# A change to a kernel

A Trainium2 kernel in Tile. Each change is traced through the code before it is run; then its result is given, and at the end why.

## The inputs

From the reference program:

~~~python
D_MODEL = 1024
BATCH = 1
SEQ = 2048
DEPTH = 1
W_RWKV = D_MODEL // 2
HD_RWKV = 64
H_RWKV = W_RWKV // HD_RWKV
LORA_DECAY = 32
LORA_ICLR = 32
LORA_GATE = 96
GN_EPS = 64e-5
W_GLA = D_MODEL - W_RWKV
DV_GLA = 128
H_GLA = W_GLA // DV_GLA
DK_GLA = DV_GLA // 2
LORA_GK = 16
GK_NORMALIZER = 16.0
GLA_CHUNK = 64
GLA_EPS = 1e-5
D_FF = ((8 * D_MODEL // 3 + 255) // 256) * 256
RMS_EPS = 1e-6
RWKV_SPLITS = (W_RWKV, W_RWKV, W_RWKV, LORA_DECAY, LORA_ICLR, LORA_GATE)
GLA_SPLITS = (H_GLA * DK_GLA, H_GLA * DK_GLA, W_GLA, W_GLA, LORA_GK)
D_RWKV_IN = sum(RWKV_SPLITS)
D_GLA_IN = sum(GLA_SPLITS)
D_IN = D_RWKV_IN + D_GLA_IN
kernel_name = "hymba_rwkv7_gla_swiglu"
_first_inputs = setup_inputs
_narrow_inputs = setup_inputs
~~~

The reference program's inputs, by name, type and shape:

~~~text
x: float32 [1, 2048, 1024]
rms1_g: float32 [1, 1024]
w_in: float32 [1, 1024, 3248]
mu_shift: float32 [1, 1696]
decay_base: float32 [1, 512]
decay_up: float32 [1, 32, 512]
iclr_base: float32 [1, 512]
iclr_up: float32 [1, 32, 512]
gate_up: float32 [1, 96, 512]
k_k: float32 [1, 512]
k_a: float32 [1, 512]
r_k: float32 [1, 8, 64]
lnx_w: float32 [1, 512]
lnx_b: float32 [1, 512]
gk_up: float32 [1, 16, 256]
gk_bias: float32 [1, 256]
gla_norm_g: float32 [1, 128]
w_out: float32 [1, 1024, 1024]
rms2_g: float32 [1, 1024]
ffn_gate: float32 [1, 1024, 2816]
ffn_up: float32 [1, 1024, 2816]
ffn_down: float32 [1, 2816, 1024]
final_g: float32 [1024]
~~~

## The kernel

This version passes the check below. Parts that the changes do not touch are left out, as marked.

~~~python
from contextlib import ExitStack
import heapq
import itertools
import math
import numpy as np
import concourse.bass as bass
import concourse.tile as tile
from concourse import mybir
F32 = mybir.dt.float32
F32R = mybir.dt.float32r
BF16 = mybir.dt.bfloat16
I32 = mybir.dt.int32
AF = mybir.ActivationFunctionType
ALU = mybir.AluOpType
PSUM = bass.MemoryType.PSUM
DRAM = bass.MemoryType.DRAM
D = 1024
KT = D // 128
D_FF = 2816
NF = D_FF // 128
BLK = 512
NCH = BLK // 64
NPR = BLK // 128
HP = 4
NZ = 26
CDEC = math.exp(-0.5)
RMS_EPS = 1e-6
GN_EPS = 64e-5
GLA_EPS = 1e-5
ZR, ZK, ZV, ZL, ZG, ZQ, ZKG, ZVG, ZOG = 0, 4, 8, 12, 13, 14, 16, 18, 22
V_MU, V_DB, V_IB, V_KK, V_KA, V_RK, V_LW, V_LB, V_GB, V_NG, V_G1 = 0, 14, 18, 22, 26, 30, 34, 38, 42, 44, 45
NV = 53
C_ID, C_MS, C_MI, C_CA, C_SEL, C_ONE, C_CEN, C_DEL = 0, 128, 192, 256, 384, 386, 514, 642
NC_ = 642 + 256
def const_block():
# ... lines 36 to 39 left out
    c[:, C_MS:C_MS + 64] = (p % 64)[:, None] < t[None, :]
    c[:, C_MI:C_MI + 64] = (p % 64)[:, None] <= t[None, :]
    same = (p // 64)[:, None] == (p // 64)[None, :]
    c[:, C_CA:C_CA + 128] = same & (p[:, None] <= p[None, :])
    c[:, C_SEL:C_SEL + 2] = (p // 64)[:, None] == np.arange(2)[None, :]
    c[:, C_ONE:C_ONE + 128] = same
    c[:, C_CEN:C_CEN + 128] = np.eye(128) - same / 64.0
# ... lines 47 to 49 left out
    c[:, C_DEL:C_DEL + 256] = d.reshape(128, 256)
    return c
class K:
    def __init__(self, tc, T, ins, out, mix_out=None):
        self.tc, self.nc, self.T, self.I, self.out = tc, tc.nc, T, ins, out
        self.mix_out = mix_out
    def build(self):
        tc, nc = self.tc, self.nc
        with ExitStack() as ctx:
            self.dram = ctx.enter_context(tc.tile_pool(name="dram", bufs=1, space=DRAM))
            self.mix = self.mix_out if self.mix_out is not None else \
                self.dram.tile([self.T // 128, 128, KT, 128], F32, name="mix")
            self.small = ctx.enter_context(tc.tile_pool(name="small", bufs=2))
            self.base = ctx.enter_context(tc.tile_pool(name="base", bufs=1))
            self.ident = self.base.tile([128, 128], F32, name="ident")
            nc.sync.dma_start(out=self.ident, in_=self.I["cst"][:, C_ID:C_ID + 128])
            with ExitStack() as a:
                self.phase_a(a)
            with ExitStack() as b:
                self.phase_b(b)
    def rsqrt(self, x, n, name, keep=None):
        nc = self.nc
        y = (keep or self.small).tile([128, n], F32, name=name + "_y", bufs=8 if keep else 2)
        t = self.small.tile([128, n], F32, name=name + "_t")
        nc.vector.tensor_scalar(out=y.bitcast(I32), in0=x.bitcast(I32), scalar1=1, scalar2=None,
                                op0=ALU.arith_shift_right)
        nc.vector.tensor_scalar(out=y.bitcast(I32), in0=y.bitcast(I32), scalar1=-1.0,
                                scalar2=float(0x5F3759DF), op0=ALU.mult, op1=ALU.add)
        for _ in range(3):
            nc.vector.tensor_tensor(out=t, in0=y, in1=y, op=ALU.mult)
            nc.vector.scalar_tensor_tensor(out=t, in0=t, scalar=-0.5, in1=x, op0=ALU.mult, op1=ALU.mult)
            nc.vector.scalar_tensor_tensor(out=y, in0=t, scalar=1.5, in1=y, op0=ALU.add, op1=ALU.mult)
        return y
    def row_scale(self, x, pool, tag, bufs, keep=None):
        nc = self.nc
        ss = self.small.tile([128, 2], F32, name="rn_ss")
        junk = pool.tile([128, 512], F32, name="rn_sq", tag=tag, bufs=bufs)
        for i in range(2):
            nc.scalar.activation(out=junk, in_=x[:, i * 512:i * 512 + 512], func=AF.Square, accum_out=ss[:, i:i + 1])
        s1 = self.small.tile([128, 1], F32, name="rn_s1")
        nc.vector.tensor_tensor(out=s1, in0=ss[:, 0:1], in1=ss[:, 1:2], op=ALU.add)
        nc.vector.tensor_scalar(out=s1, in0=s1, scalar1=1.0 / D, scalar2=RMS_EPS, op0=ALU.mult, op1=ALU.add)
        return self.rsqrt(s1, 1, "rn", keep)
    def to_channels(self, xs, g, nhi, nlo, j, pool, tag, bufs):
        nc = self.nc
        for half in range(KT // 4):
            ps = pool.tile([128, 4, 128], F32, name="tch", tag=tag, bufs=bufs)
            for k in range(4):
                kk = half * 4 + k
                nc.tensor.transpose(out=ps[:, k, :], in_=xs[:, kk * 128:(kk + 1) * 128], identity=self.ident)
            for k in range(4):
                kk = half * 4 + k
                h = nhi[:, kk, j * 128:(j + 1) * 128]
                l = nlo[:, kk, j * 128:(j + 1) * 128]
                nc.scalar.activation(out=h, in_=ps[:, k, :], func=AF.Copy, scale=g[:, kk:kk + 1])
                nc.vector.scalar_tensor_tensor(out=l, in0=ps[:, k, :], scalar=g[:, kk:kk + 1], in1=h.bitcast(F32),
                                               op0=ALU.mult, op1=ALU.subtract)
    def phase_a(self, ctx):
        tc, nc, I = self.tc, self.nc, self.I
        self.ca = ca = ctx.enter_context(tc.tile_pool(name="ca", bufs=1))
        self.s = ctx.enter_context(tc.tile_pool(name="s", bufs=2))
        self.pp = ctx.enter_context(tc.tile_pool(name="pp", bufs=1, space=PSUM))
        cst = ca.tile([128, NC_ - 128], F32, name="cst")
        nc.sync.dma_start(out=cst, in_=I["cst"][:, 128:])
        cv = lambda a, n: cst[:, a - 128:a - 128 + n]
        self.ms, self.mi, self.cau = cv(C_MS, 64), cv(C_MI, 64), cv(C_CA, 128)
        self.sel, self.one, self.cen = cv(C_SEL, 2), cv(C_ONE, 128), cv(C_CEN, 128)
        self.dlt = cv(C_DEL, 256)
        self.scn = ca.tile([128, NCH, 64], BF16, name="scn")
        nc.gpsimd.memset(self.scn, 1.0)
        nc.gpsimd.memset(self.scn[:, :, 0:1], 0.0)
        self.scn = self.scn.rearrange("p c t -> p (c t)")
        self.vec = vec = ca.tile([128, NV], F32, name="vec")
        nc.sync.dma_start(out=vec, in_=I["vec"])
        self.om = ca.tile([128, 14], F32, name="om")
        nc.vector.tensor_scalar(out=self.om, in0=vec[:, V_MU:V_MU + 14], scalar1=-1.0, scalar2=1.0,
                                op0=ALU.mult, op1=ALU.add)
        self.hv = ca.tile([128, NV], F32, name="hv")
        nc.vector.tensor_scalar(out=self.hv, in0=vec, scalar1=0.5, scalar2=None, op0=ALU.mult)
        self.oka = ca.tile([128, 4], F32, name="oka")
        nc.vector.tensor_scalar(out=self.oka, in0=self.hv[:, V_KA:V_KA + 4], scalar1=-1.0, scalar2=1.0,
                                op0=ALU.mult, op1=ALU.add)
        def stack(name, n, order):
            raw = self.s.tile([96, n], F32, name="wst_raw", tag="ta", bufs=5)
            for i in range(3):
                nc.sync.dma_start(out=raw[32 * i:32 * i + 32, :], in_=I[name])
            w = ca.tile([96, n], F32R, name="w_" + name)
            nc.scalar.copy(out=w, in_=raw)
            lo = slice(32 * order, 32 * order + 32)
            nc.vector.tensor_tensor(out=w[lo, :], in0=raw[lo, :], in1=w[lo, :].bitcast(F32), op=ALU.subtract)
            return w
        self.wd_s = stack("dup", 512, 1)
        self.wa_s = stack("iup", 512, 1)
        self.wgk_s = stack("gkup", 256, 2)
        self.wg = ca.tile([96, 512], F32, name="wg")
        nc.sync.dma_start(out=self.wg, in_=I["gup"])
        self.cr = ca.tile([128, 14], F32, name="cr")
        nc.gpsimd.memset(self.cr, 0.0)
        self.S = []
        for hp in range(HP):
            pair = [ca.tile([128, 128], F32, name=f"S{hp}_{i}") for i in range(2)]
            for t in pair:
                nc.gpsimd.memset(t, 0.0)
            self.S.append(pair)
        self.SG = []
        for j in range(2):
            t = ca.tile([128, 128], F32, name=f"SG{j}")
            nc.gpsimd.memset(t, 0.0)
            self.SG.append(t)
        self.Pm = []
        for i in range(2):
            t = ca.tile([128, NCH, 65], F32, name=f"Pm{i}")
            nc.gpsimd.memset(t[:, :, 0:1], 1.0)
            self.Pm.append(t)
        self.rkv, self.ab, self.gla, self.lo = {}, {}, {}, {}
        self.run()
    def run(self):
# ... lines 167 to 172 left out
        waiting = {}
        while q:
# ... lines 175 to 179 left out
            if isinstance(r, str):
                if r in self.done:
                    heapq.heappush(q, (max(t, self.done[r]), i, name, gen))
                else:
                    waiting.setdefault(r, []).append((t, i, name, gen))
            elif isinstance(r, tuple):
                self.done[r[0]] = t
# ... lines 187 to 193 left out
    def some(gen, n):
        while n:
            r = next(gen)
            if isinstance(r, float):
                n -= 1
            yield r
    def streams(self):
        nb = self.T // BLK
# ... lines 202 to 217 left out
        def sa():
            for b in range(nb):
                for hp in range(HP):
                    yield from self.stage_a(b, hp)
        def sa2():
            for b in range(nb):
                for hp in range(HP):
                    yield from self.stage_a2(b, hp)
        def sb():
            for b in range(nb):
                for hp in range(HP):
                    yield from self.stage_b(b, hp)
        def sg():
            for b in range(nb):
                for j in range(2):
                    yield from self.gmix(b, j)
        return [("b", sb()), ("a2", sa2()), ("a", sa()), ("g", sg()), ("z", zs())]
    def nstat(self, b):
        nc = self.nc
        rs = []
        for j in range(NPR):
            x = self.s.tile([128, D], F32, name="x", tag="b4", bufs=3)
            r0 = b * BLK + j * 128
            nc.sync.dma_start(out=x, in_=self.I["x"][r0:r0 + 128, :])
            rs.append(self.row_scale(x, self.pp, "ma", 2, self.s))
            yield 0.0
        self.lo["rs", b] = rs
    def nprep(self, b):
        nc = self.nc
        nh, nl = [], []
        rs = self.lo["rs", b]
        xb = self.I["x"][b * BLK:(b + 1) * BLK, :].rearrange("(j p) d -> p j d", p=128)
        for kp in range(KT // 2):
            x = self.s.tile([128, NPR, 256], F32, name="xk", tag="b4", bufs=3)
            nc.sync.dma_start(out=x, in_=xb[:, :, kp * 256:(kp + 1) * 256])
            for j in range(NPR):
                nc.vector.tensor_scalar(out=x[:, j, :], in0=x[:, j, :], scalar1=rs[j], scalar2=None, op0=ALU.mult)
            for i in range(2):
                k = kp * 2 + i
                ps = self.ma("tch", [128, BLK])
                for j in range(NPR):
                    nc.tensor.transpose(out=ps[:, j * 128:(j + 1) * 128], in_=x[:, j, i * 128:(i + 1) * 128],
                                        identity=self.ident)
                h = self.s.tile([128, BLK], F32R, name="nh", bufs=8)
                l = self.s.tile([128, BLK], F32R, name="nl", bufs=8)
                g = self.vec[:, V_G1 + k:V_G1 + k + 1]
                nc.scalar.activation(out=h, in_=ps, func=AF.Copy, scale=g)
                nc.vector.scalar_tensor_tensor(out=l, in0=ps, scalar=g, in1=h.bitcast(F32),
                                               op0=ALU.mult, op1=ALU.subtract)
                nh.append(h)
                nl.append(l)
            yield 0.5
        self.nh, self.nl = nh, nl
    def ma(self, name, shape):
        return self.pp.tile(shape, F32, name=name, tag="ma", bufs=2)
    def mb(self, name, shape):
        return self.pp.tile(shape, F32, name=name, tag="mb", bufs=2)
    def tz(self, name):
        return self.s.tile([128, BLK], F32, name=name, tag="tz", bufs=3)
    def ta(self, name):
        return self.s.tile([128, BLK], F32, name=name, tag="ta", bufs=5)
    def tb(self, name):
        return self.s.tile([128, BLK], F32, name=name, tag="tb", bufs=2)
    def tg(self, name):
        return self.s.tile([128, BLK], F32, name=name, tag="tg", bufs=2)
    def zmm(self, ct):
        nc = self.nc
        raw = self.s.tile([128, KT, 128], F32, name="w_raw", bufs=1)
        nc.sync.dma_start(out=raw, in_=self.I["win"][ct].rearrange("p (k c) -> p k c", k=KT))
        whi = self.s.tile([128, KT, 128], F32R, name="w_hi", bufs=2)
        wlo = self.s.tile([128, KT, 128], F32R, name="w_lo", bufs=2)
        nc.scalar.copy(out=whi, in_=raw)
        nc.gpsimd.tensor_tensor(out=wlo, in0=raw, in1=whi.bitcast(F32), op=ALU.subtract)
        ps = self.pp.tile([128, BLK], F32, name="zd", bufs=2)
# ... lines 292 to 296 left out
    def shift(self, ps, i, rows=128):
        nc = self.nc
        sh = self.s.tile([128, BLK + 1], F32, name="sh", bufs=1)
        nc.gpsimd.tensor_copy(out=sh[0:rows, 0:1], in_=self.cr[0:rows, i:i + 1])
        nc.scalar.activation(out=sh[0:rows, 1:], in_=ps[0:rows], func=AF.Copy,
                             scale=self.vec[0:rows, V_MU + i:V_MU + i + 1])
        nc.gpsimd.tensor_copy(out=self.cr[0:rows, i:i + 1], in_=sh[0:rows, BLK:BLK + 1])
        return sh
    def shifted(self, ps, i, o, rows=128):
        sh = self.shift(ps, i, rows)
        self.nc.vector.scalar_tensor_tensor(out=o[0:rows], in0=ps[0:rows], scalar=self.om[0:rows, i:i + 1],
                                            in1=sh[0:rows, 0:BLK], op0=ALU.mult, op1=ALU.add)
        return o
    ZT = 9.0
    def lora_l(self, b):
        nc = self.nc
        ps = self.zmm(ZL)
# ... lines 314 to 316 left out
        self.lo["dw", b] = self.s.tile([96, BLK], F32R, name="dw", bufs=1)
        self.lo["da", b] = self.s.tile([96, BLK], F32R, name="da", bufs=1)
        self.lo["dg", b] = self.s.tile([96, BLK], F32R, name="dg", bufs=1)
        for src, dst, same, lo in ((th[0:32], self.lo["dw", b], 0, 2), (t1[32:64], self.lo["da", b], 1, 2), (t1[64:96], self.lo["dg", b], 2, 1)):
# ... lines 321 to 326 left out
    def lora_g(self, b):
        nc = self.nc
        ps = self.zmm(ZG)
        t2 = self.shifted(ps, 13, self.tz("lor"), rows=96)
        self.lo["sg", b] = self.s.tile([96, BLK], F32, name="sg", bufs=1)
        nc.scalar.activation(out=self.lo["sg", b], in_=t2[0:96], func=AF.Tanh, scale=0.5)
        nc.vector.tensor_scalar(out=self.lo["sg", b], in0=self.lo["sg", b], scalar1=0.5, scalar2=0.5, op0=ALU.mult, op1=ALU.add)
        yield self.ZT
        yield (f"g{b}",)
    def rz(self, b, hp):
        nc = self.nc
        k = self.shifted(self.zmm(ZK + hp), 4 + hp, self.s.tile([128, BLK], F32, name="k", bufs=2))
        yield self.ZT
        r = self.shifted(self.zmm(ZR + hp), hp, self.s.tile([128, BLK], F32, name="r", bufs=2))
        yield self.ZT
        ps = self.zmm(ZV + hp)
        sh = self.shift(ps, 8 + hp)
        v = self.s.tile([128, NPR, 2, 64], F32, name="v", bufs=2)
# ... lines 345 to 354 left out
    def stage_a(self, b, hp):
# ... lines 356 to 363 left out
        hs = slice(hp * 128, (hp + 1) * 128)
# ... lines 365 to 368 left out
        nc.tensor.matmul(out=u, lhsT=self.wd_s[:, hs], rhs=self.lo["dw", b], start=True, stop=True)
# ... lines 370 to 372 left out
        nc.tensor.matmul(out=u, lhsT=self.wa_s[:, hs], rhs=self.lo["da", b], start=True, stop=True)
# ... lines 374 to 382 left out
        kk = self.ta("kk")
# ... lines 384 to 391 left out
        rin = self.small.tile([128, NPR, 2], F32, name="rin")
# ... lines 393 to 412 left out
        bk = s.tile([128, NPR, 4, 64], F32, name="bk", tag="b4", bufs=3)
        nc.vector.tensor_tensor(out=bk[:, :, 0:4:3, :], in0=p4(bh), in1=p4(pinv), op=ALU.mult)
        nc.vector.tensor_tensor(out=bk[:, :, 1:3, :], in0=p4(k2), in1=p4(pinv), op=ALU.mult)
        ar = s.tile([128, 2, BLK], F32, name="ar", bufs=2)
# ... lines 417 to 419 left out
        e = s.tile([128, 2, NCH, 64], F32, name="e", bufs=2)
        ra = []
        ar3 = ar.rearrange("p y (c t) -> p y c t", t=64)
        bkc = lambda c: bk[:, c // 2, (c % 2) * 2:(c % 2) * 2 + 2, :].rearrange("p x t -> p (x t)")
        for g in range(NCH // 4):
            rg = s.tile([128, 2, 4, 64], F32, name="ra", bufs=4)
# ... lines 426 to 438 left out
        bkt = []
        for g in range(2):
# ... lines 441 to 443 left out
            t = s.tile([128, 4, 128], F32, name="bkt", bufs=3)
# ... lines 445 to 451 left out
        uv = []
        for g in range(2):
            t = s.tile([128, 2, 2, 128], F32, name="uv", bufs=3)
# ... lines 455 to 464 left out
        bv = s.tile([128, BLK], F32, name="bv", bufs=2)
# ... lines 466 to 471 left out
    def stage_a2(self, b, hp):
        nc, s = self.nc, self.s
        yield f"a1{b}.{hp}"
        Pm, ar, e, ra, bkt, uv, bv = self.ab.pop((b, hp))
        R = s.tile([128, NPR, 2, 2, 64], F32, name="R", bufs=2)
# ... lines 477 to 479 left out
        nc.scalar.copy(out=R[:, :, 0].rearrange("p a h d -> p a (h d)"), in_=atp)
        ln = s.tile([128, 32, 32], F32, name="ln", bufs=1)
# ... lines 482 to 493 left out
        nc.scalar.copy(out=R[:, :, 1], in_=upp)
        lm = s.tile([128, 32, 8], F32, name="lm", bufs=1)
        nc.gpsimd.tensor_copy(out=lm, in_=self.dlt.rearrange("p (k i) -> p k i", i=8))
        lt = s.tile([128, 32, 8], F32, name="lt", bufs=1)
# ... lines 498 to 504 left out
        ui = s.tile([128, 8, 32], F32, name="ui", bufs=1)
        nc.vector.transpose(out=ui.rearrange("p a (i x) -> p i x a", x=4), in_=lm.rearrange("p k i -> p i k"))
        yield 0.5
        X = R
# ... lines 509 to 511 left out
        def each(ps, g, f):
            for i in range(2):
                for h in range(2):
                    for par in range(2):
                        f(ps, i, 2 * g + i, h, par)
# ... lines 517 to 544 left out
        wt = s.tile([128, BLK], F32, name="wt", bufs=1)
        nc.scalar.copy(out=wt, in_=wtp.rearrange("p a t -> p (a t)"))
# ... lines 547 to 549 left out
    def stage_b(self, b, hp):
        nc, s = self.nc, self.s
        yield f"a2{b}.{hp}"
        Pm, ar, ra, bkt, uv, X, wt, bv = self.ab.pop((b, hp))
        col = lambda base: self.vec[:, base + hp:base + hp + 1]
        hs = slice(hp * 128, (hp + 1) * 128)
        yp = self.pp.tile([128, NPR, 128], F32, name="yp", bufs=1)
        S = self.S[hp]
        for c in range(NCH):
# ... lines 559 to 562 left out
            ch = self.pp.tile([128, 2, 128], F32, name="ch", bufs=1)
# ... lines 564 to 566 left out
            st = s.tile([128, 128], F32, name="st", bufs=1)
# ... lines 568 to 580 left out
        va = self.small.tile([128, 2 * NPR], F32, name="va")
# ... lines 582 to 584 left out
        rs = self.rsqrt(va, 2 * NPR, "gn")
# ... lines 586 to 598 left out
        nc.tensor.matmul(out=gp, lhsT=self.wg[:, hs], rhs=self.lo["sg", b], start=True, stop=True)
# ... lines 600 to 604 left out
    def store_mix(self, b, k, m):
        t0 = b * NPR
        self.nc.sync.dma_start(out=self.mix[t0:t0 + NPR, :, k, :].rearrange("j p c -> p j c"),
                               in_=m.rearrange("p (j c) -> p j c", c=128))
    def glaz(self, b, j):
# ... lines 610 to 612 left out
        nc.tensor.matmul(out=u, lhsT=self.wgk_s[:, j * 128:(j + 1) * 128], rhs=self.lo["dg", b], start=True, stop=True)
# ... lines 614 to 625 left out
        pc = self.small.tile([128, NCH], F32, name="gpc", bufs=2)
        nc.gpsimd.tensor_copy(out=pc.unsqueeze(2), in_=c3(eb)[:, :, 63:64])
        ps = self.zmm(ZQ + j)
        q = s.tile([128, BLK], F32, name="gq", bufs=1)
        nc.vector.scalar_tensor_tensor(out=q, in0=ps, scalar=0.125, in1=eb, op0=ALU.mult, op1=ALU.mult)
        yield self.ZT
        ps = self.zmm(ZKG + j)
        k = s.tile([128, BLK], F32, name="gkk", bufs=1)
        nc.vector.tensor_tensor(out=k, in0=ps, in1=m, op=ALU.mult)
        yield self.ZT
        V = s.tile([128, 2, NPR, 128], F32, name="gV", bufs=1)
# ... lines 637 to 647 left out
        for h in range(2):
            ps = self.zmm(ZOG + 2 * j + h)
            so = s.tile([128, BLK], F32, name="gso", bufs=2)
# ... lines 651 to 655 left out
    def gmix(self, b, jj):
# ... lines 657 to 659 left out
        SG = self.SG[jj]
        kp = self.mb("gkp", [128, NPR, 128])
# ... lines 662 to 664 left out
        nc.scalar.copy(out=kt, in_=kp)
# ... lines 666 to 674 left out
        SS = s.tile([128, NCH, 128], F32, name="gss", bufs=1)
        nc.gpsimd.tensor_copy(out=SS[:, 0, :], in_=SG)
        yield 3.0
        for c in range(NCH):
            st = s.tile([128, 128], F32, name="gst", bufs=1)
# ... lines 680 to 684 left out
        for h in range(2):
# ... lines 686 to 701 left out
            yield 3.0
            sq = self.tg("gsq")
            nc.scalar.activation(out=sq, in_=op.rearrange("p a v -> p (a v)"), func=AF.Square)
            va = self.small.tile([128, NPR], F32, name="gva")
            nc.vector.tensor_reduce(out=va, in_=sq.rearrange("p (a v) -> p a v", v=128), op=ALU.add,
                                    axis=mybir.AxisListType.X)
            nc.vector.tensor_scalar(out=va, in0=va, scalar1=1.0 / 128, scalar2=GLA_EPS, op0=ALU.mult, op1=ALU.add)
            rs = self.rsqrt(va, NPR, "gr")
            yield 3.0
            on = self.tg("gon")
            nc.vector.tensor_tensor(out=on.rearrange("p (a v) -> p a v", v=128), in0=op,
                                    in1=rs.unsqueeze(2).to_broadcast([128, NPR, 128]), op=ALU.mult)
            otp = self.mb("gotp", [128, BLK])
            for i in range(NPR):
                nc.tensor.transpose(out=otp[:, i * 128:(i + 1) * 128], in_=on[:, i * 128:(i + 1) * 128],
                                    identity=self.ident)
            yield 2.0
            yield f"go{b}.{jj}.{h}"
            so = self.gla.pop((b, jj, h))
            m = self.tg("gm")
            nc.vector.scalar_tensor_tensor(out=m, in0=otp, scalar=self.hv[:, V_NG:V_NG + 1], in1=so,
                                           op0=ALU.mult, op1=ALU.mult)
            self.store_mix(b, HP + 2 * jj + h, m)
            yield 1.0
    def phase_b(self, ctx):
        tc, nc, I, T = self.tc, self.nc, self.I, self.T
        HT = min(1024, T)
        NT = HT // 128
        NB = HT // 512
        cb = ctx.enter_context(tc.tile_pool(name="cb", bufs=1))
        u = ctx.enter_context(tc.tile_pool(name="u", bufs=1))
        pp = ctx.enter_context(tc.tile_pool(name="pb", bufs=1, space=PSUM))
        g2 = cb.tile([128, KT], F32, name="g2")
        nc.sync.dma_start(out=g2, in_=I["g2"])
        hs1 = self.dram.tile([T - HT if T > HT else 128, D], F32, name="hs1")
        def split(src, name):
            raw = u.tile([128, 1024], F32, name="raw", bufs=3)
            nc.sync.dma_start(out=raw, in_=src)
            hi = u.tile([128, 1024], F32R, name=name + "h", tag="W", bufs=16)
            lo = u.tile([128, 1024], F32R, name=name + "l", tag="W", bufs=16)
            nc.scalar.copy(out=hi, in_=raw)
            nc.vector.tensor_tensor(out=lo, in0=raw, in1=hi.bitcast(F32), op=ALU.subtract)
            return hi, lo
        def new_n2():
            return [u.tile([128, KT, HT], F32R, name=n, bufs=1) for n in ("n2h", "n2l")]
        wo = [split(I["wout"][k * 128:(k + 1) * 128, :], "wo") for k in range(KT)]
        n2 = new_n2()
        H = []
        for t in range(T // 128):
            raw = u.tile([128, KT, 128], F32, name="raw", bufs=3)
            nc.sync.dma_start(out=raw, in_=self.mix[t])
            mh = u.tile([128, KT, 128], F32R, name="mh", tag="hid", bufs=5)
            ml = u.tile([128, KT, 128], F32R, name="ml", tag="hid", bufs=5)
            nc.scalar.copy(out=mh, in_=raw)
            nc.vector.tensor_tensor(out=ml, in0=raw, in1=mh.bitcast(F32), op=ALU.subtract)
            if t < NT:
                h = u.tile([128, D], F32, name="h", bufs=8)
            else:
                h = u.tile([128, D], F32, name="hx", tag="hid", bufs=5)
            nc.sync.dma_start(out=h, in_=I["x"][t * 128:(t + 1) * 128, :])
            for d in range(2):
                ps = pp.tile([128, 512], F32, name="dn", bufs=3)
                ds = slice(d * 512, d * 512 + 512)
                for k in range(KT):
                    nc.tensor.matmul(out=ps, lhsT=mh[:, k, :], rhs=wo[k][0][:, ds], start=(k == 0), stop=False)
                    nc.tensor.matmul(out=ps, lhsT=mh[:, k, :], rhs=wo[k][1][:, ds], start=False, stop=False)
                    nc.tensor.matmul(out=ps, lhsT=ml[:, k, :], rhs=wo[k][0][:, ds], start=False, stop=(k == KT - 1))
                nc.vector.tensor_tensor(out=h[:, ds], in0=ps, in1=h[:, ds], op=ALU.add)
            if t < NT:
                H.append(h)
                hn = u.tile([128, D], F32, name="hn", bufs=1)
                rs = self.row_scale(h, pp, "tp", 1)
                nc.vector.tensor_scalar(out=hn, in0=h, scalar1=rs, scalar2=None, op0=ALU.mult)
                self.to_channels(hn, g2, n2[0], n2[1], t, pp, "tp", 1)
            else:
                nc.sync.dma_start(out=hs1[(t - NT) * 128:(t - NT + 1) * 128, :], in_=h)
        for half in range(T // HT):
            if half:
                n2 = new_n2()
                for t in range(NT):
                    hr = u.tile([128, D], F32, name="raw", bufs=3)
                    nc.sync.dma_start(out=hr, in_=hs1[t * 128:(t + 1) * 128, :])
                    rs = self.row_scale(hr, pp, "tp", 1)
                    nc.vector.tensor_scalar(out=hr, in0=hr, scalar1=rs, scalar2=None, op0=ALU.mult)
                    self.to_channels(hr, g2, n2[0], n2[1], t, pp, "tp", 1)
                H = []
                for t in range(NT):
                    h = u.tile([128, D], F32, name="h", bufs=8)
                    nc.sync.dma_start(out=h, in_=hs1[t * 128:(t + 1) * 128, :])
                    H.append(h)
            for g in range(NF // 2):
                hid, wd = [], []
                for f in (2 * g, 2 * g + 1):
                    wg = split(I["wg"][f], "wg")
                    wu = split(I["wu"][f], "wu")
                    hh = u.tile([128, HT], F32R, name="hh", tag="hid", bufs=5)
                    hl = u.tile([128, HT], F32R, name="hl", tag="hid", bufs=5)
                    for nb in range(NB):
                        ts = slice(nb * 512, nb * 512 + 512)
                        gps = pp.tile([128, 512], F32, name="gps", bufs=2)
                        ups = pp.tile([128, 512], F32, name="ups", bufs=2)
                        for w, ps in ((wg, gps), (wu, ups)):
                            for k in range(KT):
                                ks = slice(k * 128, (k + 1) * 128)
                                nc.tensor.matmul(out=ps, lhsT=w[0][:, ks], rhs=n2[0][:, k, ts],
                                                 start=(k == 0), stop=False)
                                nc.tensor.matmul(out=ps, lhsT=w[0][:, ks], rhs=n2[1][:, k, ts],
                                                 start=False, stop=False)
                                nc.tensor.matmul(out=ps, lhsT=w[1][:, ks], rhs=n2[0][:, k, ts],
                                                 start=False, stop=(k == KT - 1))
                        sg = u.tile([128, 512], F32, name="sg", bufs=2)
                        nc.scalar.activation(out=sg, in_=gps, func=AF.Silu)
                        nc.vector.tensor_tensor(out=sg, in0=sg, in1=ups, op=ALU.mult)
                        nc.scalar.copy(out=hh[:, ts], in_=sg)
                        nc.vector.tensor_tensor(out=hl[:, ts], in0=sg, in1=hh[:, ts].bitcast(F32), op=ALU.subtract)
                    hid.append((hh, hl))
                    wd.append(split(I["wd"][f * 128:(f + 1) * 128, :], "wd"))
                for t in range(NT):
                    ts = slice(t * 128, (t + 1) * 128)
                    for d in range(2):
                        ds = slice(d * 512, d * 512 + 512)
                        ps = pp.tile([128, 512], F32, name="dn", bufs=3)
                        for i in range(2):
                            nc.tensor.matmul(out=ps, lhsT=hid[i][0][:, ts], rhs=wd[i][0][:, ds],
                                             start=(i == 0), stop=False)
                            nc.tensor.matmul(out=ps, lhsT=hid[i][0][:, ts], rhs=wd[i][1][:, ds],
                                             start=False, stop=False)
                            nc.tensor.matmul(out=ps, lhsT=hid[i][1][:, ts], rhs=wd[i][0][:, ds],
                                             start=False, stop=(i == 1))
                        nc.vector.tensor_tensor(out=H[t][:, ds], in0=ps, in1=H[t][:, ds], op=ALU.add)
            gbf = u.tile([128, D], F32, name="gbf", tag="hid", bufs=5)
            nc.sync.dma_start(out=gbf, in_=I["gf"].partition_broadcast(128))
            for t in range(NT):
                o = u.tile([128, D], F32, name="o", tag="raw", bufs=3)
                rs = self.row_scale(H[t], pp, "tp", 1)
                nc.vector.scalar_tensor_tensor(out=o, in0=H[t], scalar=rs, in1=gbf, op0=ALU.mult, op1=ALU.mult)
                r0 = half * HT + t * 128
                nc.sync.dma_start(out=self.out[r0:r0 + 128, :], in_=o)
def layout(inp):
    a = {k: np.asarray(v) for k, v in inp.items()}
    x = a["x"][0]
    w = a["w_in"][0]
    tiles = []
    def cols(*rng):
        t = np.zeros((D, 128), np.float32)
        o = 0
        for lo, n in rng:
            t[:, o:o + n] = w[:, lo:lo + n]
            o += n
        tiles.append(t)
    for i in range(12):
        cols((i * 128, 128))
    cols((1536, 64), (3232, 16))
    cols((1600, 96))
    for i in range(12):
        cols((1696 + i * 128, 128))
    win = np.ascontiguousarray(np.stack(tiles).reshape(NZ, KT, 128, 128).transpose(0, 2, 1, 3)).reshape(NZ, 128, D)
    vec = np.zeros((128, NV), np.float32)
    mu = a["mu_shift"][0]
    vec[:, 0:12] = mu[:1536].reshape(12, 128).T
    vec[0:64, 12] = mu[1536:1600]
    vec[0:96, 13] = mu[1600:1696]
    for o, n in ((V_DB, "decay_base"), (V_IB, "iclr_base"), (V_KK, "k_k"), (V_KA, "k_a"), (V_RK, "r_k"),
                 (V_LW, "lnx_w"), (V_LB, "lnx_b")):
        vec[:, o:o + 4] = a[n][0].reshape(4, 128).T
    vec[:, V_GB:V_GB + 2] = a["gk_bias"][0].reshape(2, 128).T
    vec[:, V_NG] = a["gla_norm_g"][0]
    vec[:, V_G1:V_G1 + KT] = a["rms1_g"][0].reshape(KT, 128).T
    gkup = np.zeros((32, 256), np.float32)
    gkup[0:16] = a["gk_up"][0]
    ff = lambda m: np.ascontiguousarray(m.reshape(KT, 128, NF, 128).transpose(2, 1, 0, 3)).reshape(NF, 128, D)
    c = np.ascontiguousarray
    return {
        "x": c(x), "win": win, "vec": vec, "cst": const_block(),
        "g2": c(a["rms2_g"][0].reshape(KT, 128).T), "gf": c(a["final_g"]),
        "dup": c(a["decay_up"][0]), "iup": c(a["iclr_up"][0]), "gup": c(a["gate_up"][0]), "gkup": gkup,
        "wout": c(a["w_out"][0]), "wg": ff(a["ffn_gate"][0]), "wu": ff(a["ffn_up"][0]), "wd": c(a["ffn_down"][0]),
    }
def kernel(x, rms1_g, w_in, mu_shift, decay_base, decay_up, iclr_base, iclr_up, gate_up, k_k, k_a, r_k,
# ... lines 881 to 889 left out
    ins = {n: nc.dram_tensor("in_" + n, v.shape, mybir.dt.from_np(v.dtype), kind="ExternalInput").ap()
           for n, v in arrays.items()}
    T = arrays["x"].shape[0]
    out = nc.dram_tensor("out_0", (T, D), F32, kind="ExternalOutput").ap()
# ... lines 894 to 898 left out
~~~

## The check

Each version is built for the chip and then run in the instruction-level simulator with its race detector on. The run must end, and the outputs must be finite and agree with the reference within bounds. A version can fail by a data race, a semaphore race, a deadlock, NaN or inf, wrong values, a read of memory that it has not written, or a refusal by the build. The simulator fills memory that was never written with NaN and refuses most reads of bytes that still belong to an earlier tile. Tile gives a tile its slot at its first write; tiles of one tag take their slots in the order in which the code first writes them, while other ready work may be reordered; a deadlock over slots is found when the kernel is built.

## Change 1, to the kernel above

~~~diff
--- before.py
+++ after.py
@@ -63,13 +63,11 @@
             self.base = ctx.enter_context(tc.tile_pool(name="base", bufs=1))
             self.ident = self.base.tile([128, 128], F32, name="ident")
             nc.sync.dma_start(out=self.ident, in_=self.I["cst"][:, C_ID:C_ID + 128])
-            with ExitStack() as a:
-                self.phase_a(a)
-            with ExitStack() as b:
-                self.phase_b(b)
+            self.phase_a(ctx)
+            self.phase_b()
     def rsqrt(self, x, n, name, keep=None):
         nc = self.nc
-        y = (keep or self.small).tile([128, n], F32, name=name + "_y", bufs=8 if keep else 2)
+        y = (keep or self.small).tile([128, n], F32, name=name + "_y", bufs=16 if keep else 2)
         t = self.small.tile([128, n], F32, name=name + "_t")
         nc.vector.tensor_scalar(out=y.bitcast(I32), in0=x.bitcast(I32), scalar1=1, scalar2=None,
                                 op0=ALU.arith_shift_right)
@@ -80,30 +78,18 @@
             nc.vector.scalar_tensor_tensor(out=t, in0=t, scalar=-0.5, in1=x, op0=ALU.mult, op1=ALU.mult)
             nc.vector.scalar_tensor_tensor(out=y, in0=t, scalar=1.5, in1=y, op0=ALU.add, op1=ALU.mult)
         return y
-    def row_scale(self, x, pool, tag, bufs, keep=None):
+    def row_scale(self, x, junk, keep=None):
         nc = self.nc
         ss = self.small.tile([128, 2], F32, name="rn_ss")
-        junk = pool.tile([128, 512], F32, name="rn_sq", tag=tag, bufs=bufs)
         for i in range(2):
             nc.scalar.activation(out=junk, in_=x[:, i * 512:i * 512 + 512], func=AF.Square, accum_out=ss[:, i:i + 1])
+        return self.row_rs(ss, keep)
+    def row_rs(self, ss, keep=None):
+        nc = self.nc
         s1 = self.small.tile([128, 1], F32, name="rn_s1")
         nc.vector.tensor_tensor(out=s1, in0=ss[:, 0:1], in1=ss[:, 1:2], op=ALU.add)
         nc.vector.tensor_scalar(out=s1, in0=s1, scalar1=1.0 / D, scalar2=RMS_EPS, op0=ALU.mult, op1=ALU.add)
         return self.rsqrt(s1, 1, "rn", keep)
-    def to_channels(self, xs, g, nhi, nlo, j, pool, tag, bufs):
-        nc = self.nc
-        for half in range(KT // 4):
-            ps = pool.tile([128, 4, 128], F32, name="tch", tag=tag, bufs=bufs)
-            for k in range(4):
-                kk = half * 4 + k
-                nc.tensor.transpose(out=ps[:, k, :], in_=xs[:, kk * 128:(kk + 1) * 128], identity=self.ident)
-            for k in range(4):
-                kk = half * 4 + k
-                h = nhi[:, kk, j * 128:(j + 1) * 128]
-                l = nlo[:, kk, j * 128:(j + 1) * 128]
-                nc.scalar.activation(out=h, in_=ps[:, k, :], func=AF.Copy, scale=g[:, kk:kk + 1])
-                nc.vector.scalar_tensor_tensor(out=l, in0=ps[:, k, :], scalar=g[:, kk:kk + 1], in1=h.bitcast(F32),
-                                               op0=ALU.mult, op1=ALU.subtract)
     def phase_a(self, ctx):
         tc, nc, I = self.tc, self.nc, self.I
         self.ca = ca = ctx.enter_context(tc.tile_pool(name="ca", bufs=1))
@@ -133,7 +119,7 @@
             raw = self.s.tile([96, n], F32, name="wst_raw", tag="ta", bufs=5)
             for i in range(3):
                 nc.sync.dma_start(out=raw[32 * i:32 * i + 32, :], in_=I[name])
-            w = ca.tile([96, n], F32R, name="w_" + name)
+            w = self.s.tile([96, n], F32R, name="w_" + name, bufs=1)
             nc.scalar.copy(out=w, in_=raw)
             lo = slice(32 * order, 32 * order + 32)
             nc.vector.tensor_tensor(out=w[lo, :], in0=raw[lo, :], in1=w[lo, :].bitcast(F32), op=ALU.subtract)
@@ -239,7 +225,7 @@
             x = self.s.tile([128, D], F32, name="x", tag="b4", bufs=3)
             r0 = b * BLK + j * 128
             nc.sync.dma_start(out=x, in_=self.I["x"][r0:r0 + 128, :])
-            rs.append(self.row_scale(x, self.pp, "ma", 2, self.s))
+            rs.append(self.row_scale(x, self.ma("rn_sq", [128, 512]), self.s))
             yield 0.0
         self.lo["rs", b] = rs
     def nprep(self, b):
@@ -252,14 +238,15 @@
             nc.sync.dma_start(out=x, in_=xb[:, :, kp * 256:(kp + 1) * 256])
             for j in range(NPR):
                 nc.vector.tensor_scalar(out=x[:, j, :], in0=x[:, j, :], scalar1=rs[j], scalar2=None, op0=ALU.mult)
+            h2 = self.s.tile([128, 2, BLK], F32R, name="nh", bufs=4)
+            l2 = self.s.tile([128, 2, BLK], F32R, name="nl", bufs=4)
             for i in range(2):
                 k = kp * 2 + i
                 ps = self.ma("tch", [128, BLK])
                 for j in range(NPR):
                     nc.tensor.transpose(out=ps[:, j * 128:(j + 1) * 128], in_=x[:, j, i * 128:(i + 1) * 128],
                                         identity=self.ident)
-                h = self.s.tile([128, BLK], F32R, name="nh", bufs=8)
-                l = self.s.tile([128, BLK], F32R, name="nl", bufs=8)
+                h, l = h2[:, i], l2[:, i]
                 g = self.vec[:, V_G1 + k:V_G1 + k + 1]
                 nc.scalar.activation(out=h, in_=ps, func=AF.Copy, scale=g)
                 nc.vector.scalar_tensor_tensor(out=l, in0=ps, scalar=g, in1=h.bitcast(F32),
@@ -723,120 +710,155 @@
                                            op0=ALU.mult, op1=ALU.mult)
             self.store_mix(b, HP + 2 * jj + h, m)
             yield 1.0
-    def phase_b(self, ctx):
-        tc, nc, I, T = self.tc, self.nc, self.I, self.T
+    SEQ = {
+        "W": [("nh", 4)] * 4 + [("nl", 4)] * 4 + [("w_hi", 2)] * 2 + [("w_lo", 2)] * 2 + [("gV", 1)],
+        "W2": [("gss", 1), ("R", 2), ("e", 2), ("e", 2)],
+        "raw": [("w_raw", 1)] + [("b4", 3)] * 3,
+        "H": [("gss", 1), ("ln", 1)] + [("ar", 2)] * 2 + [("e", 2)] * 2 + [("R", 2)] * 2,
+        "n2": [("ra", 4)] * 4 + [("k", 2)] * 2 + [("r", 2)] * 2 + [("v", 2)] * 2 + [("ta", 5)] * 5 + [("gq", 1),
+               ("gkk", 1)] + [("gso", 2)] * 2 + [("tg", 2)] * 2 + [("bkt", 3)] * 3 + [("uv", 3)] * 3
+              + [("tb", 2)] * 2 + [("bv", 2)] * 2 + [("wt", 1)],
+        "hid": [("tz", 3)] * 3 + [("dg", 1), ("dw", 1), ("da", 1), ("sh", 1), ("sg", 1)],
+        "act": [("w_dup", 1), ("w_iup", 1)],
+        "dn": [("zd", 2), ("zd", 2), ("ch", 1), ("yp", 1)],
+    }
+    def bt(self, cls, name, shape, dtype=F32):
+        seq = self.SEQ[cls]
+        i = self.nb_[cls] = self.nb_.get(cls, -1) + 1
+        tag, bufs = seq[i % len(seq)]
+        return (self.pp if cls == "dn" else self.s).tile(shape, dtype, name=name, tag=tag, bufs=bufs)
+    def split(self, src, name, cls="W"):
+        nc = self.nc
+        raw = self.bt("raw", "raw", [128, 1024])
+        nc.sync.dma_start(out=raw, in_=src)
+        hi = self.bt(cls, name + "h", [128, 1024], F32R)
+        lo = self.bt(cls, name + "l", [128, 1024], F32R)
+        nc.scalar.copy(out=hi, in_=raw)
+        nc.vector.tensor_tensor(out=lo, in0=raw, in1=hi.bitcast(F32), op=ALU.subtract)
+        return hi, lo
+    def phase_b(self):
+        nc, I, T = self.nc, self.I, self.T
+        self.nb_ = {}
         HT = min(1024, T)
         NT = HT // 128
         NB = HT // 512
-        cb = ctx.enter_context(tc.tile_pool(name="cb", bufs=1))
-        u = ctx.enter_context(tc.tile_pool(name="u", bufs=1))
-        pp = ctx.enter_context(tc.tile_pool(name="pb", bufs=1, space=PSUM))
-        g2 = cb.tile([128, KT], F32, name="g2")
+        g2 = self.base.tile([128, KT], F32, name="g2")
         nc.sync.dma_start(out=g2, in_=I["g2"])
-        hs1 = self.dram.tile([T - HT if T > HT else 128, D], F32, name="hs1")
-        def split(src, name):
-            raw = u.tile([128, 1024], F32, name="raw", bufs=3)
-            nc.sync.dma_start(out=raw, in_=src)
-            hi = u.tile([128, 1024], F32R, name=name + "h", tag="W", bufs=16)
-            lo = u.tile([128, 1024], F32R, name=name + "l", tag="W", bufs=16)
-            nc.scalar.copy(out=hi, in_=raw)
-            nc.vector.tensor_tensor(out=lo, in0=raw, in1=hi.bitcast(F32), op=ALU.subtract)
-            return hi, lo
-        def new_n2():
-            return [u.tile([128, KT, HT], F32R, name=n, bufs=1) for n in ("n2h", "n2l")]
-        wo = [split(I["wout"][k * 128:(k + 1) * 128, :], "wo") for k in range(KT)]
-        n2 = new_n2()
-        H = []
+        hs = self.dram.tile([T, D], F32, name="hs")
+        rs, n2 = {}, {}
+        def prep(half, nb):
+            r0 = half * HT + nb * 512
+            hb = hs[r0:r0 + 512, :].rearrange("(j p) d -> p j d", p=128)
+            for kp in range(KT // 2):
+                x = self.bt("raw", "hk", [128, 4, 256])
+                nc.sync.dma_start(out=x, in_=hb[:, :, kp * 256:(kp + 1) * 256])
+                for j in range(4):
+                    r = rs[r0 // 128 + j]
+                    if j % 2:
+                        nc.scalar.activation(out=x[:, j, :], in_=x[:, j, :], func=AF.Copy, scale=r)
+                    else:
+                        nc.vector.tensor_scalar(out=x[:, j, :], in0=x[:, j, :], scalar1=r, scalar2=None, op0=ALU.mult)
+                for i in range(2):
+                    k = kp * 2 + i
+                    ps = self.ma("tcn", [128, 512])
+                    for j in range(4):
+                        nc.tensor.transpose(out=ps[:, j * 128:(j + 1) * 128], in_=x[:, j, i * 128:(i + 1) * 128],
+                                            identity=self.ident)
+                    h = self.bt("n2", "n2h", [128, 512], F32R)
+                    l = self.bt("n2", "n2l", [128, 512], F32R)
+                    g = g2[:, k:k + 1]
+                    nc.scalar.activation(out=h, in_=ps, func=AF.Copy, scale=g)
+                    nc.vector.scalar_tensor_tensor(out=l, in0=ps, scalar=g, in1=h.bitcast(F32),
+                                                   op0=ALU.mult, op1=ALU.subtract)
+                    n2[nb, k] = (h, l)
+        wo = [self.split(I["wout"][k * 128:(k + 1) * 128, :], "wo", "W" if k < 6 else "W2") for k in range(KT)]
         for t in range(T // 128):
-            raw = u.tile([128, KT, 128], F32, name="raw", bufs=3)
+            raw = self.bt("raw", "raw", [128, KT, 128])
             nc.sync.dma_start(out=raw, in_=self.mix[t])
-            mh = u.tile([128, KT, 128], F32R, name="mh", tag="hid", bufs=5)
-            ml = u.tile([128, KT, 128], F32R, name="ml", tag="hid", bufs=5)
-            nc.scalar.copy(out=mh, in_=raw)
-            nc.vector.tensor_tensor(out=ml, in0=raw, in1=mh.bitcast(F32), op=ALU.subtract)
-            if t < NT:
-                h = u.tile([128, D], F32, name="h", bufs=8)
-            else:
-                h = u.tile([128, D], F32, name="hx", tag="hid", bufs=5)
+            mh, ml = [], []
+            for i in range(2):
+                a = raw[:, i * 4:i * 4 + 4, :]
+                mh.append(self.bt("hid", "mh", [128, 4, 128], F32R))
+                ml.append(self.bt("hid", "ml", [128, 4, 128], F32R))
+                nc.scalar.copy(out=mh[i], in_=a)
+                nc.vector.tensor_tensor(out=ml[i], in0=a, in1=mh[i].bitcast(F32), op=ALU.subtract)
+            h = self.bt("raw", "hx", [128, D])
             nc.sync.dma_start(out=h, in_=I["x"][t * 128:(t + 1) * 128, :])
+            ss = self.small.tile([128, 2], F32, name="rn_ss")
             for d in range(2):
-                ps = pp.tile([128, 512], F32, name="dn", bufs=3)
+                ps = self.pp.tile([128, 512], F32, name="op", tag="zd", bufs=2)
                 ds = slice(d * 512, d * 512 + 512)
                 for k in range(KT):
-                    nc.tensor.matmul(out=ps, lhsT=mh[:, k, :], rhs=wo[k][0][:, ds], start=(k == 0), stop=False)
-                    nc.tensor.matmul(out=ps, lhsT=mh[:, k, :], rhs=wo[k][1][:, ds], start=False, stop=False)
-                    nc.tensor.matmul(out=ps, lhsT=ml[:, k, :], rhs=wo[k][0][:, ds], start=False, stop=(k == KT - 1))
+                    a, l = mh[k // 4][:, k % 4, :], ml[k // 4][:, k % 4, :]
+                    nc.tensor.matmul(out=ps, lhsT=a, rhs=wo[k][0][:, ds], start=(k == 0), stop=False)
+                    nc.tensor.matmul(out=ps, lhsT=a, rhs=wo[k][1][:, ds], start=False, stop=False)
+                    nc.tensor.matmul(out=ps, lhsT=l, rhs=wo[k][0][:, ds], start=False, stop=(k == KT - 1))
                 nc.vector.tensor_tensor(out=h[:, ds], in0=ps, in1=h[:, ds], op=ALU.add)
-            if t < NT:
+                nc.scalar.activation(out=raw[:, 0:4, :].rearrange("p k c -> p (k c)"), in_=h[:, ds], func=AF.Square,
+                                     accum_out=ss[:, d:d + 1])
+            nc.sync.dma_start(out=hs[t * 128:(t + 1) * 128, :], in_=h)
+            rs[t] = self.row_rs(ss, self.s)
+            if t % 4 == 3 and t < NT:
+                prep(0, t // 4)
+        for half in range(T // HT):
+            H = []
+            for t in range(NT):
+                h = self.bt("H", "h", [128, D])
+                nc.sync.dma_start(out=h, in_=hs[half * HT + t * 128:half * HT + (t + 1) * 128, :])
                 H.append(h)
-                hn = u.tile([128, D], F32, name="hn", bufs=1)
-                rs = self.row_scale(h, pp, "tp", 1)
-                nc.vector.tensor_scalar(out=hn, in0=h, scalar1=rs, scalar2=None, op0=ALU.mult)
-                self.to_channels(hn, g2, n2[0], n2[1], t, pp, "tp", 1)
-            else:
-                nc.sync.dma_start(out=hs1[(t - NT) * 128:(t - NT + 1) * 128, :], in_=h)
-        for half in range(T // HT):
-            if half:
-                n2 = new_n2()
-                for t in range(NT):
-                    hr = u.tile([128, D], F32, name="raw", bufs=3)
-                    nc.sync.dma_start(out=hr, in_=hs1[t * 128:(t + 1) * 128, :])
-                    rs = self.row_scale(hr, pp, "tp", 1)
-                    nc.vector.tensor_scalar(out=hr, in0=hr, scalar1=rs, scalar2=None, op0=ALU.mult)
-                    self.to_channels(hr, g2, n2[0], n2[1], t, pp, "tp", 1)
-                H = []
-                for t in range(NT):
-                    h = u.tile([128, D], F32, name="h", bufs=8)
-                    nc.sync.dma_start(out=h, in_=hs1[t * 128:(t + 1) * 128, :])
-                    H.append(h)
             for g in range(NF // 2):
-                hid, wd = [], []
-                for f in (2 * g, 2 * g + 1):
-                    wg = split(I["wg"][f], "wg")
-                    wu = split(I["wu"][f], "wu")
-                    hh = u.tile([128, HT], F32R, name="hh", tag="hid", bufs=5)
-                    hl = u.tile([128, HT], F32R, name="hl", tag="hid", bufs=5)
+                last = g == NF // 2 - 1
+                hid, wd = {}, []
+                for f in range(2):
+                    wg = self.split(I["wg"][2 * g + f], "wg")
+                    wu = self.split(I["wu"][2 * g + f], "wu")
                     for nb in range(NB):
-                        ts = slice(nb * 512, nb * 512 + 512)
-                        gps = pp.tile([128, 512], F32, name="gps", bufs=2)
-                        ups = pp.tile([128, 512], F32, name="ups", bufs=2)
+                        gps = self.ma("gps", [128, 512])
+                        ups = self.mb("ups", [128, 512])
                         for w, ps in ((wg, gps), (wu, ups)):
                             for k in range(KT):
                                 ks = slice(k * 128, (k + 1) * 128)
-                                nc.tensor.matmul(out=ps, lhsT=w[0][:, ks], rhs=n2[0][:, k, ts],
-                                                 start=(k == 0), stop=False)
-                                nc.tensor.matmul(out=ps, lhsT=w[0][:, ks], rhs=n2[1][:, k, ts],
-                                                 start=False, stop=False)
-                                nc.tensor.matmul(out=ps, lhsT=w[1][:, ks], rhs=n2[0][:, k, ts],
-                                                 start=False, stop=(k == KT - 1))
-                        sg = u.tile([128, 512], F32, name="sg", bufs=2)
+                                h, l = n2[nb, k]
+                                nc.tensor.matmul(out=ps, lhsT=w[0][:, ks], rhs=h, start=(k == 0), stop=False)
+                                nc.tensor.matmul(out=ps, lhsT=w[0][:, ks], rhs=l, start=False, stop=False)
+                                nc.tensor.matmul(out=ps, lhsT=w[1][:, ks], rhs=h, start=False, stop=(k == KT - 1))
+                        sg = self.bt("act", "sgu", [128, 512])
                         nc.scalar.activation(out=sg, in_=gps, func=AF.Silu)
                         nc.vector.tensor_tensor(out=sg, in0=sg, in1=ups, op=ALU.mult)
-                        nc.scalar.copy(out=hh[:, ts], in_=sg)
-                        nc.vector.tensor_tensor(out=hl[:, ts], in0=sg, in1=hh[:, ts].bitcast(F32), op=ALU.subtract)
-                    hid.append((hh, hl))
-                    wd.append(split(I["wd"][f * 128:(f + 1) * 128, :], "wd"))
+                        hh = self.bt("hid", "hh", [128, 512], F32R)
+                        hl = self.bt("hid", "hl", [128, 512], F32R)
+                        nc.scalar.copy(out=hh, in_=sg)
+                        nc.vector.tensor_tensor(out=hl, in0=sg, in1=hh.bitcast(F32), op=ALU.subtract)
+                        hid[f, nb] = (hh, hl)
+                    wd.append(self.split(I["wd"][(2 * g + f) * 128:(2 * g + f + 1) * 128, :], "wd"))
+                if last:
+                    if (half + 1) * HT < T:
+                        for nb in range(NB):
+                            prep(half + 1, nb)
+                    gbf = self.bt("W", "gbf", [128, D])
+                    nc.sync.dma_start(out=gbf, in_=I["gf"].partition_broadcast(128))
                 for t in range(NT):
-                    ts = slice(t * 128, (t + 1) * 128)
+                    ts = slice((t % 4) * 128, (t % 4 + 1) * 128)
+                    if last:
+                        o = self.bt("raw", "o", [128, D])
+                        ss = self.small.tile([128, 2], F32, name="rn_ss")
                     for d in range(2):
                         ds = slice(d * 512, d * 512 + 512)
-                        ps = pp.tile([128, 512], F32, name="dn", bufs=3)
-                        for i in range(2):
-                            nc.tensor.matmul(out=ps, lhsT=hid[i][0][:, ts], rhs=wd[i][0][:, ds],
-                                             start=(i == 0), stop=False)
-                            nc.tensor.matmul(out=ps, lhsT=hid[i][0][:, ts], rhs=wd[i][1][:, ds],
-                                             start=False, stop=False)
-                            nc.tensor.matmul(out=ps, lhsT=hid[i][1][:, ts], rhs=wd[i][0][:, ds],
-                                             start=False, stop=(i == 1))
+                        ps = self.bt("dn", "dn", [128, 512])
+                        for f in range(2):
+                            hh, hl = hid[f, t // 4]
+                            nc.tensor.matmul(out=ps, lhsT=hh[:, ts], rhs=wd[f][0][:, ds], start=(f == 0), stop=False)
+                            nc.tensor.matmul(out=ps, lhsT=hh[:, ts], rhs=wd[f][1][:, ds], start=False, stop=False)
+                            nc.tensor.matmul(out=ps, lhsT=hl[:, ts], rhs=wd[f][0][:, ds], start=False, stop=(f == 1))
                         nc.vector.tensor_tensor(out=H[t][:, ds], in0=ps, in1=H[t][:, ds], op=ALU.add)
-            gbf = u.tile([128, D], F32, name="gbf", tag="hid", bufs=5)
-            nc.sync.dma_start(out=gbf, in_=I["gf"].partition_broadcast(128))
-            for t in range(NT):
-                o = u.tile([128, D], F32, name="o", tag="raw", bufs=3)
-                rs = self.row_scale(H[t], pp, "tp", 1)
-                nc.vector.scalar_tensor_tensor(out=o, in0=H[t], scalar=rs, in1=gbf, op0=ALU.mult, op1=ALU.mult)
-                r0 = half * HT + t * 128
-                nc.sync.dma_start(out=self.out[r0:r0 + 128, :], in_=o)
+                        if last:
+                            nc.scalar.activation(out=o[:, ds], in_=H[t][:, ds], func=AF.Square,
+                                                 accum_out=ss[:, d:d + 1])
+                    if last:
+                        r = self.row_rs(ss)
+                        nc.vector.scalar_tensor_tensor(out=o, in0=H[t], scalar=r, in1=gbf, op0=ALU.mult, op1=ALU.mult)
+                        r0 = half * HT + t * 128
+                        nc.sync.dma_start(out=self.out[r0:r0 + 128, :], in_=o)
 def layout(inp):
     a = {k: np.asarray(v) for k, v in inp.items()}
     x = a["x"][0]
~~~

### Trace

1. Hunks in order.
- `build`: both phases run under one `ctx`. `rsqrt`: kept `rn_y` gets bufs 16 instead of 8.
- `row_scale` takes `junk`. New `row_rs`. `to_channels` is removed.
- `stack`: `w_dup`, `w_iup`, `w_gkup` move from `ca` to `s`, bufs 1.
- `nstat`: junk comes from `self.ma`. `nprep`: `nh`/`nl` become pairs [128,2,512], bufs 4.
- `SEQ`/`bt`/`split`: phase B tiles borrow phase A tags.
- `phase_b`: `hs` in DRAM, `g2` in `base`, `prep`, split `mh`/`ml`, sums of squares inside the projection and final loops.

2. SBUF space. `nh`, `nl`: 8×2048 = 4×4096, equal. The three stacked weights keep their bytes and only change pool. Growth is 8×32 = 256 bytes of `rn_y` plus 32 of `g2`: 288.
Visible bytes of `s`, before: b4 12288, nh+nl 32768, tz/ta/tb/tg 24576, w_raw/w_hi/w_lo 20480, sh 2080, dw/da/dg/sg 8192, k/r/v 12288, ar/e/ra 24576, bkt/uv 12288, bv 4096, R 8192, ln 4096, lm/lt/ui 3072, wt 2048, st/gst 1024, gq/gkk 4096, gV/gso/gss 12288, rn_y 256. Sum 188704.
`ca` with weights is 21184, `base` 512, `small` about 900. Total about 211300, and 211588 after. The Trainium skill's SBUF page gives about 208 KiB usable, 212992. That leaves about 1400 bytes. Left-out lines of `gmix`, `glaz`, `zmm` and others may hold more tiles, so this stays a small residual risk rather than a fault.

3. PSUM: zd 2, ma 2, mb 2, ch 1, yp 1 = 8 banks. Phase B adds no tag: `op` uses zd, `gps`/`tcn` ma, `ups` mb, `dn` cycles zd, zd, ch, yp. `ch` was 256 fp32, but PSUM slots are padded to one bank, so 512 fp32 fit.

4. Do borrowed slots hold the tiles? The 1024-wide ones: nh/nl 2×512, w_hi/w_lo 8×128, gV 2×4×128, gss 8×128, R 4×2×2×64, e 2×8×64, ar 2×512, ln 32×32, w_raw, b4. All are 4096 bytes. The 512-wide ones: ra 2×4×64, v 4×2×64, bkt 4×128, uv 2×2×128, the rest BLK, sh 513. All sufficient. The [96,512] tags (dg, dw, da, sg, w_dup, w_iup) reserve bytes on all 128 partitions. Each `bufs` in `SEQ` equals the phase A value, and each tag occurs no more often per cycle than its bufs, except where checked next.

5. Can a cycle deadlock? Each `SEQ` list except W2, H and dn is used with tag counts equal to bufs, so it is enough that a tile is dead before the allocation one cycle length later.
- W, length 4+4+2+2+1 = 13. `wo` k=0..5 takes indices 0..11. k=6,7 takes W2: gss, R, e, e. Group 0 starts at 12 (gV), then 13 (nh), after the projection's last matmul. Each group allocates 12. `wd` of f=0 is at offsets 4 and 5 of one group's f order, and offset+13 falls in the next group, after the t loop. `gbf` of half 0 is index 12+132 = 144, with 13 later again in the next half. Closed by the loop order.
- H, length 8, needs 8: gss 1, ln 1, ar 2, e 2, R 2. W2's gss, R, e, e are `wo` tiles, dead when the H loop begins after the t loop over 16.

6. n2 length: 4+2+2+2+5+1+1+2+2+3+3+2+2+1 = 32. Need: 2 nb × 8 k × 2 = 32. `prep(0,0)` at t=3 and `prep(0,1)` at t=7 fill it. `prep(half + 1, nb)` stands after both f trips of group 10, so every gate and up matmul of half 0 precedes the reuse. Had it stood before the f loop, group 10's gate and up matmuls would read half 1's tiles from `n2[nb, k]`; it does not.

7. hid length 3+5 = 8. A projection row block takes 4, a group takes 2×2×2 = 8, all read in the t loop before the next group. raw length 4: a block takes `raw` and `hx`; `raw` lives to the second Square, and index+4 is two blocks later or an `hk` of the `prep` after t=3 or t=7. `hk` and `o` are short-lived. act: two tags, each dead after `hl`.

8. `rs`: t=0..15 keeps up to 16 `rn_y` tiles. rs 8..15 live until `prep(1,*)`; with 8 bufs that count would just fit too, and 16 is ample. In the last loop `row_rs(ss)` uses `small`, bufs 2, one at a time.

9. Does phase B wait on phase A? `raw` reads `self.mix[t]`, a DRAM tile (or output) whose writes come from `store_mix`; Tile tracks these reads after writes. Borrowed tags are first written in code order, so all phase A tiles of a tag come first. `self.w_*` last reads are in phase A, and the release waits for them.

10. `hs`: rows t are written by `nc.sync.dma_start(out=hs[...], in_=h)`. `prep(0,0)` reads rows 0..511 after t=3, `prep(0,1)` rows 512..1023 after t=7, `prep(1,*)` rows 1024..2047 in half 0's last group. The same queue would not order these, as the skill's DMA page warns, but they are tracked tile accesses with semaphores. The rearranged read has contiguous 256-element runs.

11. Values. Square of `h[:, 0:512]` writes `raw[:, 0:4, :]` after the adds; `mh`/`ml` already read it, tracked as WAR. `ss` columns 0 and 1 are both written before `row_rs`. `mh[k // 4][:, k % 4, :]` is k's channel block. `ts` = (t%4)·128 with `hid[f, t // 4]` picks the right tokens. In the last group each `H[t][:, ds]` is final after its add, then squared into `o[:, ds]`, later overwritten by the product.

12. Operand rules. `scale=r` is a [128,1] fp32 operand on ScalarE, which the skill's ScalarE page allows. VectorE operations have at most one PSUM input. F32R operands come from writes in F32R. `h2[:, i]` gives [128,512], both halves written before `self.nh` is published. Left-out `zmm` reads them; the view keeps the old shape.

13. Weighing: no live count exceeds its bufs, no read precedes its writer, and no operand is illegal. The riskiest new access is reuse of n2 slots by `prep(half + 1, nb)`, closed by its place under `if last:` after the f loop. The remaining doubt is the narrow SBUF margin behind left-out tiles. The forecast is a pass.

Verdict before the run: it passes the check (chance of passing: 83 in 100).

### Result

The version passed the check.

## Why change 1 passed

A near version deadlocked:

~~~text
DeadlockException: Deadlock detected!
Tile raw_12632 (needed by I-12633, InstDMACopy from kernel.py::777) is waiting for a slot of tag 'w_raw' of pool 's' (bufs=1); all of that tag's slots are held by raw_12464.
Tile wol_12461 (needed by I-12463, InstTensorTensor from kernel.py::737) is waiting for a slot of tag 'gss' of pool 's' (bufs=1); all of that tag's slots are held by woh_12454.
Tile hx_12558 (needed by I-12559, InstDMACopy from kernel.py::786) is waiting for a slot of tag 'b4' of pool 's' (bufs=3); all of that tag's slots are held by hx_12474, raw_12458, raw_12548.
[cut]
~~~

From that version to this one:

~~~diff
--- before.py
+++ after.py
@@ -713,5 +713,5 @@
     SEQ = {
         "W": [("nh", 4)] * 4 + [("nl", 4)] * 4 + [("w_hi", 2)] * 2 + [("w_lo", 2)] * 2 + [("gV", 1)],
-        "W2": [("gss", 1), ("e", 2), ("R", 2)],
+        "W2": [("gss", 1), ("R", 2), ("e", 2), ("e", 2)],
         "raw": [("w_raw", 1)] + [("b4", 3)] * 3,
         "H": [("gss", 1), ("ln", 1)] + [("ar", 2)] * 2 + [("e", 2)] * 2 + [("R", 2)] * 2,
~~~

`wo` splits all eight row blocks before the projection loop, and every `t` reads both members of each `wo[k]`. All sixteen tiles stay live until t=15. Twelve sit in "W"; k=6 and k=7 need four more from "W2", so the deciding rule, from the code and the message, is that no tag there may be asked for more live tiles than its `bufs`.

The list `[("gss", 1), ("R", 2), ("e", 2), ("e", 2)]` gives gss, R, e, e: one tile on `gss`, one on `R`, two on `e` with two slots.

The near list `[("gss", 1), ("e", 2), ("R", 2)]` has length 3, so `i % len(seq)` sends the fourth tile, the low part of k=7, back to `gss`. The message says exactly that: `wol_12461` waits for `gss`, held by `woh_12454`, the high part of k=6. That one is released only after the projection's last matmul that reads it, and every projection group also needs `wol_12461`. The other waits follow: `raw_12458` (k=7) and `raw_12464` (the first mix block) keep their slots, so `hx_12558` and `raw_12632` queue behind them.

The build found it, so no program reached a chip.

The trace in hindsight. The forecast was right. Step 5 decided it, listing "k=6,7 takes W2: gss, R, e, e", with step 4 bounding each tag by its bufs; it never said outright that these four must coexist with one `gss` slot. Step 5 is false in "Each `SEQ` list except W2, H and dn is used with tag counts equal to bufs", so far as it excepts H and dn: H has gss 1, ln 1, ar 2, e 2, R 2 and dn has zd 2, ch 1, yp 1, all equal to bufs; only W2 falls short, with R once of 2. The space sums recount correctly. Step 2's doubt about left-out tiles rested on unseen lines; the pass settles that the build finds room.

To carry over. When tiles borrow slots from a cyclic list of tags, run the list for every tile live at once, wrap-around included, and compare each tag's live count with its `bufs`.
